# A change to a kernel

A Trainium2 kernel in Tile for eight cores. Each change is traced through the code before it is run; then its result is given, and at the end why.

## The inputs

From the reference program:

~~~python
D_MODEL = 1024
BATCH = 1
SEQ = 1024
DEPTH = 1
LRU_WIDTH = D_MODEL
LRU_HEADS = 8
LRU_HEAD_DIM = LRU_WIDTH // LRU_HEADS
LRU_C = 8.0
CONV_WIDTH = 4
DN_HEADS = 8
DN_HEAD_K = 128
DN_HEAD_V = 128
DN_KEY_DIM = DN_HEADS * DN_HEAD_K
DN_VALUE_DIM = DN_HEADS * DN_HEAD_V
DN_CONV_DIM = 2 * DN_KEY_DIM + DN_VALUE_DIM
CHUNK = 64
D_MIX = LRU_WIDTH + DN_VALUE_DIM
D_IN = 2 * LRU_WIDTH + DN_CONV_DIM + DN_VALUE_DIM + 2 * DN_HEADS
SPLITS = [LRU_WIDTH, 2 * LRU_WIDTH, 2 * LRU_WIDTH + DN_CONV_DIM,
          2 * LRU_WIDTH + DN_CONV_DIM + DN_VALUE_DIM,
          2 * LRU_WIDTH + DN_CONV_DIM + DN_VALUE_DIM + DN_HEADS]
EPS = 1e-6
kernel_name = "hymba_rglru_gated_deltanet_trunk"
_drawn_inputs = setup_float32
def setup_float32(seed: int = 0) -> dict:
    key = jax.random.key(0)
    ks = jax.random.split(key, 20)
    nrm = jax.random.normal
    L = DEPTH
    x = nrm(ks[0], (BATCH, SEQ, D_MODEL), jnp.float32)
    norm_w = 1.0 + 0.01 * nrm(ks[1], (L, D_MODEL), jnp.float32)
    w_in = nrm(ks[2], (L, D_MODEL, D_IN), jnp.float32) * D_MODEL ** -0.5
    lru_conv_w = nrm(ks[3], (L, CONV_WIDTH, LRU_WIDTH), jnp.float32) * CONV_WIDTH ** -0.5
    lru_conv_b = 0.01 * nrm(ks[4], (L, LRU_WIDTH), jnp.float32)
    lru_wa = nrm(ks[5], (L, LRU_HEADS, LRU_HEAD_DIM, LRU_HEAD_DIM), jnp.float32) * LRU_HEAD_DIM ** -0.5
    lru_ba = 0.01 * nrm(ks[6], (L, LRU_WIDTH), jnp.float32)
    lru_wx = nrm(ks[7], (L, LRU_HEADS, LRU_HEAD_DIM, LRU_HEAD_DIM), jnp.float32) * LRU_HEAD_DIM ** -0.5
    lru_bx = 0.01 * nrm(ks[8], (L, LRU_WIDTH), jnp.float32)
    a0 = jax.random.uniform(ks[9], (L, LRU_WIDTH), jnp.float32, 0.9, 0.999)
    s = a0 ** (1.0 / LRU_C)
    lru_lambda = jnp.log(s) - jnp.log1p(-s)
    lru_norm_w = 1.0 + 0.01 * nrm(ks[10], (L, LRU_WIDTH), jnp.float32)
    dn_conv_w = nrm(ks[11], (L, CONV_WIDTH, DN_CONV_DIM), jnp.float32) * CONV_WIDTH ** -0.5
    dn_A_log = jnp.log(jax.random.uniform(ks[12], (L, DN_HEADS), jnp.float32, 1.0, 16.0))
    dt = jnp.exp(jax.random.uniform(ks[13], (L, DN_HEADS), jnp.float32,
                                    float(np.log(1e-3)), float(np.log(1e-1))))
    dn_dt_bias = dt + jnp.log(-jnp.expm1(-dt))
    dn_norm_w = 1.0 + 0.01 * nrm(ks[14], (L, DN_HEAD_V), jnp.float32)
    w_out = nrm(ks[15], (L, D_MIX, D_MODEL), jnp.float32) * D_MIX ** -0.5
    final_norm_w = 1.0 + 0.01 * nrm(ks[16], (D_MODEL,), jnp.float32)
    return {"x": x, "norm_w": norm_w, "w_in": w_in, "lru_conv_w": lru_conv_w,
            "lru_conv_b": lru_conv_b, "lru_wa": lru_wa, "lru_ba": lru_ba, "lru_wx": lru_wx,
            "lru_bx": lru_bx, "lru_lambda": lru_lambda, "lru_norm_w": lru_norm_w,
            "dn_conv_w": dn_conv_w, "dn_A_log": dn_A_log, "dn_dt_bias": dn_dt_bias,
            "dn_norm_w": dn_norm_w, "w_out": w_out, "final_norm_w": final_norm_w}
def setup_float32(seed=0):
    import zlib
    import numpy as np
    out = dict(_drawn_inputs(seed))
    spreads = {}
    factors = {'norm_w': 18.871,
     'lru_ba': 64.0,
     'lru_bx': 61.613,
     'lru_norm_w': 200.0,
     'dn_norm_w': 200.0,
     'final_norm_w': 184.742,
     'lru_conv_b': 26.392}
    for name, (base, spread) in spreads.items():
        noise = np.random.default_rng([zlib.crc32(name.encode()), seed]).standard_normal(out[name].shape)
        drawn = base * np.exp(spread * noise) if base else spread * noise
        out[name] = __import__('jax').numpy.asarray(drawn.astype(out[name].dtype))
    for name, factor in factors.items():
        out[name] = (out[name] * factor).astype(out[name].dtype)
    return out
def setup_inputs():
    return {k: jnp.asarray(v).astype(jnp.bfloat16) for k, v in setup_float32(0).items()}
~~~

## The kernel

This version passes the check below.

~~~python
import math
import concourse.bass as bass
from concourse import mybir
BF = mybir.dt.bfloat16
F32 = mybir.dt.float32
A = mybir.AluOpType
AF = mybir.ActivationFunctionType
ET = mybir.EngineType
GRP = [list(range(8))]
CORES = ("core_a", "core_b", "hbm")
NOSYNC = mybir.DependencyInfo(mybir.DependencyClass.NoSync, mybir.DependencyReason.DATA)
SYNC = mybir.DependencyInfo(mybir.DependencyClass.Sync, mybir.DependencyReason.DATA)
def input_shard_spec():
    return {
        "lru_conv_w": (None, None, CORES),
        "lru_conv_b": (None, CORES),
        "lru_wa": (None, CORES, None, None),
        "lru_ba": (None, CORES),
        "lru_wx": (None, CORES, None, None),
        "lru_bx": (None, CORES),
        "lru_lambda": (None, CORES),
        "lru_norm_w": (None, CORES),
        "dn_A_log": (None, CORES),
        "dn_dt_bias": (None, CORES),
    }
def kernel(tc, ins, outs):
    nc = tc.nc
    V, S, T, G = nc.vector, nc.scalar, nc.tensor, nc.gpsimd
    pid = nc.partition_id()
    x = ins["x"][0]
    wv = ins["w_in"][0].rearrange("(k p) c -> p k c", p=128)
    wg = wv[:, :, 0:6144].rearrange("p k (g c) -> p k g c", g=6)
    out = outs[0][0]
    SETS = ["natural_log_exp_and_others", "exp_and_others", "silu_and_others", "natural_log_exp_and_others", "silu_and_others", "natural_log_exp_and_others"]
    phases = {i: [] for i in range(6)}
    def order(i, ph):
        for q in phases.get(ph, []):
            tc.add_manual_dep(i.ins, q.ins.name, NOSYNC, reason="table order")
    def table(ph):
        pre = S.preload_act_table_set(SETS[ph])
        order(pre, ph - 1)
        if ph:
            phases[ph - 1].append(pre)
    def act(ph, **kw):
        i = S.activation(**kw)
        if ph is not None:
            order(i, ph - 1)
            phases[ph].append(i)
        return i
    with (
        tc.sbuf_pool(name="sb", bufs=1) as sb,
        tc.psum_pool(name="pp", bufs=4) as pp,
        tc.psum_pool(name="pc", bufs=4) as pc_,
        nc.allow_non_contiguous_dma(reason="small parameter columns"),
        tc.manual_schedule(engines={ET.PE, ET.Activation, ET.DVE}),
    ):
        def ps(dt=F32, n=512):
            return pp.tile([128, n], dt, name="ps", tag="ps")
        def psc(dt=F32, n=512):
            return pc_.tile([128, n], dt, name="psc", tag="psc")
        def t_(shape, dt, name, tag=None):
            return sb.tile(shape, dt, name=name, tag=tag or name)
        def H(h, n=512):
            return slice(h * n, h * n + n)
        def c4(t):
            return t.rearrange("p (c t) -> p c t", t=128)
        table(0)
        xTp = [t_([128, 2, 1024], BF, "xT%d" % k, ("thr", "thi", "tu", "a2")[k]) for k in range(4)]
        xT = [xTp[k // 2][:, k % 2] for k in range(8)]
        for k in range(8):
            nc.sync.dma_start_transpose(out=xT[k], in_=x[:, k * 128:k * 128 + 128])
        wt = [t_([128, 8, 128], BF, "w%d" % g) for g in range(6)]
        def loadw(g, eng):
            return eng.dma_start(out=wt[g][:], in_=wg[:, :, g, bass.ds(pid * 128, 128)])
        nwc = t_([128, 8], BF, "nwc")
        wba = t_([128, 8, 16], BF, "wba")
        prw = t_([128, 128], BF, "prw")
        prm = t_([128, 2], BF, "prm")
        loadw(3, S)
        loadw(2, S)
        S.dma_start(out=wba[:], in_=wv[:, :, 6144:6160])
        G.dma_start(out=nwc[:], in_=ins["norm_w"][0].rearrange("(k p) -> p k", p=128))
        V.memset(prw[:], 0.0)
        ident = t_([128, 128], BF, "ident")
        G.memset(ident[:], 1.0)
        def sel(t, pattern, op, base, cm):
            G.affine_select(out=t, in_=t, pattern=pattern, compare_op=op, fill=0.0, base=base, channel_multiplier=cm)
        sel(ident[:], [[1, 128]], A.is_equal, 0, -1)
        ones = t_([128, 512], BF, "ones")
        V.memset(ones[:], 1.0)
        o1k = t_([128, 128], BF, "o1k")
        V.memset(o1k[:], 1.0 / 1024)
        cst = t_([128, 4], F32, "cst")
        V.memset(cst[:, 0:1], 1e-6)
        V.memset(cst[:, 1:2], 1.28e-10)
        V.memset(cst[:, 2:3], 1e-18)
        V.memset(cst[:, 3:4], math.log(0.5))
        ones32 = t_([128, 128], F32, "ones32")
        V.memset(ones32[:], 1.0)
        o128 = t_([128, 128], BF, "o128")
        V.memset(o128[:], 1.0 / 128)
        inv = t_([128, 64, 128], BF, "inv", "every")
        zt = [None] + [inv[:, 8 * (l - 1):8 * l] for l in range(1, 7)]
        X = inv[:, 48:56]
        XT = inv[:, 56:64]
        for l in range(1, 7):
            V.tensor_copy(out=zt[l], in_=ident[:].unsqueeze(1).to_broadcast([128, 8, 128]))
        for g in (1, 0, 2):
            G.dma_start(out=prw[10 + 4 * g:14 + 4 * g, :], in_=ins["dn_conv_w"][0][:, bass.ds(pid * 128 + g * 1024, 128)])
        for j, nm in enumerate(("dn_A_log", "dn_dt_bias")):
            G.dma_start(out=prm[:, j:j + 1], in_=ins[nm][0:1, 0:1].to_broadcast([128, 1]))
        G.dma_start(out=prw[0:4, :], in_=ins["lru_conv_w"][0])
        for r, nm in ((7, "lru_lambda"), (5, "lru_ba"), (6, "lru_bx"), (4, "lru_conv_b"), (8, "lru_norm_w"), (9, "dn_norm_w")):
            G.dma_start(out=prw[r:r + 1, :], in_=ins[nm][:, :])
        tri32 = t_([128, 128], F32, "tri32")
        G.memset(tri32[:], 1.0)
        sel(tri32[:], [[1, 128]], A.is_ge, 0, -1)
        mk2 = t_([128, 2, 128], BF, "mk2")
        G.memset(mk2[:], 1.0)
        sel(mk2[:, 0], [[1, 128]], A.is_gt, 0, -1)
        sel(mk2[:, 1], [[1, 128]], A.is_ge, 0, -1)
        lvm = t_([128, 7, 128], BF, "lvm")
        for l in range(7):
            b = 1 << l
            n = 64 // b
            m = lvm[:, l].rearrange("p (n o) -> p n o", o=2 * b)
            G.memset(lvm[:, l], 0.0)
            G.memset(m[:, :, b:2 * b], -1.0)
            sel(m, [[-2 * b, n], [0, 2 * b]], A.is_ge, 0, 1)
            sel(m, [[2 * b, n], [0, 2 * b]], A.is_ge, b - 1, -1)
        for g in (0, 4, 1, 5):
            loadw(g, nc.sync)
        xo = t_([128, 1024], BF, "xo")
        nc.sync.dma_start(out=xo[:], in_=x[bass.ds(pid * 128, 128), :])
        wa = t_([128, 2, 128], BF, "wa")
        nc.sync.dma_start(out=wa[:, 0], in_=ins["lru_wa"][0, 0])
        nc.sync.dma_start(out=wa[:, 1], in_=ins["lru_wx"][0, 0])
        wo = t_([128, 16, 1024], BF, "wo")
        wov = ins["w_out"][0].rearrange("(k p) d -> p k d", p=128)
        for i in range(4):
            nc.sync.dma_start(out=wo[:, 4 * i:4 * i + 4], in_=wov[:, 4 * i:4 * i + 4])
        fw = t_([128, 1024], BF, "fw")
        nc.sync.dma_start(out=fw[:], in_=ins["final_norm_w"][:].partition_broadcast(128))
        pending = []
        def later(fn):
            pending.append(fn)
        def flush(n=None):
            while pending:
                pending.pop(0)()
        queue = []
        def F(n):
            for _ in range(n):
                due, pending[:] = list(pending), []
                if queue:
                    try:
                        next(queue[0])
                    except StopIteration:
                        queue.pop(0)
                for fn in due:
                    fn()
        def drain(until):
            while until in queue:
                F(1)
        warm = psc()
        for i in range(14):
            T.matmul(warm[:], lhsT=o1k[:], rhs=ones[:], start=True, stop=True)
        nwf = t_([128, 8], F32, "nwf")
        V.tensor_copy(out=nwf[:], in_=nwc[:])
        hT = t_([128, 8, 1024], BF, "hT")
        sq = [t_([128, 1024], BF, "sq%d" % i) for i in range(3)]
        sa = sq[2]
        acck = [ps(), ps()]
        accq = [ps(), ps()]
        wb = t_([128, 8, 2], BF, "wb")
        vpid = V.partition_id()
        def mm(o, g, k, h):
            T.matmul(o[:], lhsT=wt[g][:, k], rhs=hT[:, k, H(h)], start=k == 0, stop=k == 7)
        for k in range(8):
            V.tensor_scalar(out=hT[:, k], in0=xT[k], scalar1=nwf[:, k:k + 1], scalar2=None, op0=A.mult)
            s = sq[k % 2] if k else sa
            for h in range(2) if k == 7 else (None,):
                c = H(h) if k == 7 else slice(0, 1024)
                act(None, out=s[:, c], in_=xT[k][:, c], func=AF.Square)
                if k:
                    V.tensor_tensor(out=sa[:, c], in0=sa[:, c], in1=s[:, c], op=A.add)
            for g, a_ in ((3, acck), (2, accq)):
                for h in range(2):
                    mm(a_[h], g, k, h)
            if k == 5:
                for j in range(2):
                    V.tensor_copy(out=wb[:, :, j:j + 1], in_=wba[:, :, bass.ds(vpid + 8 * j, 1)])
        rs = t_([128, 1024], F32, "rs")
        pss = [psc(), psc()]
        for h in range(2):
            T.matmul(pss[h][:], lhsT=o1k[:], rhs=sa[:, H(h)], start=True, stop=True)
        for h in range(2):
            act(0, out=rs[:, H(h)], in_=pss[h][:], func=AF.Ln, bias=cst[:, 0:1])
            act(0, out=rs[:, H(h)], in_=rs[:, H(h)], func=AF.Exp, scale=-0.5)
        pads = {}
        def evac(o, name, h, pad=3):
            if h == 0:
                pads[name] = t_([128, 1024 + pad], BF, "pad_" + name)
                if pad:
                    V.memset(pads[name][:, 0:pad], 0.0)
            V.tensor_tensor(out=pads[name][:, pad + h * 512:pad + h * 512 + 512], in0=o[:], in1=rs[:, H(h)], op=A.mult)
        def proj(g, name, pad=3):
            for h in range(2):
                o = ps()
                for k in range(8):
                    mm(o, g, k, h)
                    if k % 2:
                        if k == 7:
                            later(lambda o=o, h=h: evac(o, name, h, pad))
                        yield
        def conv1(name, d0, h, alloc):
            p = alloc()
            for j in range(4):
                T.matmul(p[:], lhsT=dg[:, d0 + j], rhs=pads[name][:, h * 512 + j:h * 512 + j + 512], start=j == 0, stop=j == 3)
            return p
        def conv(name, d0, fn):
            for h in range(2):
                p = ps()
                for j in range(4):
                    T.matmul(p[:], lhsT=dg[:, d0 + j], rhs=pads[name][:, h * 512 + j:h * 512 + j + 512], start=j == 0, stop=j == 3)
                    if j % 2:
                        if j == 3:
                            later(lambda p=p, h=h: fn(p, h))
                        yield
        ppr = psc(BF, 128)
        T.transpose(ppr[:], prw[:], ident[:])
        pf = t_([128, 24], F32, "pf")
        V.tensor_copy(out=pf[:, 0:22], in_=ppr[:, 0:22])
        V.tensor_copy(out=pf[:, 22:24], in_=prm[:])
        dg = t_([128, 16, 128], BF, "dg")
        for j in range(4):
            V.tensor_scalar(out=dg[:, j], in0=ident[:], scalar1=pf[:, 14 + j:15 + j], scalar2=0.5, op0=A.mult, op1=A.mult)
        for d, c in ((4, 10), (12, 0), (8, 18)):
            G.tensor_tensor(out=dg[:, d:d + 4], in0=ident[:].unsqueeze(1).to_broadcast([128, 4, 128]), in1=pf[:, c:c + 4].unsqueeze(2).to_broadcast([128, 4, 128]), op=A.mult)
        lam = t_([128, 4], F32, "lam")
        V.tensor_scalar(out=lam[:, 0:1], in0=pf[:, 7:8], scalar1=-1.0, scalar2=None, op0=A.mult)
        V.tensor_tensor(out=lam[:, 1:2], in0=lam[:, 0:1], in1=pf[:, 7:8], op=A.min)
        for h in range(2):
            evac(acck[h], "k", h)
        pb = psc()
        for c in range(8):
            for k in range(8):
                T.matmul(pb[:, 2 * c:2 * c + 2], lhsT=hT[:, k, c * 128:c * 128 + 128], rhs=wb[:, k], start=k == 0, stop=k == 7)
        for c in range(8):
            T.matmul(pb[:, 16 + c:17 + c], lhsT=rs[0:1, c * 128:c * 128 + 128], rhs=ones32[0:1, 0:1], start=True, stop=True)
        ck = [conv1("k", 0, h, psc) for h in range(2)]
        tk = t_([128, 20, 8], F32, "tk")
        beta, sp, ab, g_, gc, e1, e2, el, s1, nk, ssk, gl, half, rt, be, al = (tk[:, i] for i in range(16))
        V.memset(half, 0.5)
        V.tensor_copy(out=rt, in_=pb[:, 16:24])
        ba = pb[:, 0:16].rearrange("p (c t) -> p t c", t=2)
        V.tensor_tensor(out=al, in0=ba[:, 1], in1=rt, op=A.mult)
        nea = t_([128, 1], F32, "nea")
        act(0, out=nea[:], in_=pf[:, 22:23], func=AF.Exp)
        act(0, out=lam[:, 1:2], in_=lam[:, 1:2], func=AF.Exp)
        act(0, out=lam[:, 1:2], in_=lam[:, 1:2], func=AF.Ln, bias=1.0)
        V.tensor_scalar(out=sp, in0=al, scalar1=pf[:, 23:24], scalar2=None, op0=A.add)
        V.scalar_tensor_tensor(out=ab, in0=sp, scalar=-1.0, in1=sp, op0=A.mult, op1=A.min)
        act(0, out=ab, in_=ab, func=AF.Exp)
        act(0, out=ab, in_=ab, func=AF.Ln, bias=1.0)
        V.tensor_tensor(out=be, in0=ba[:, 0], in1=rt, op=A.mult)
        V.tensor_scalar(out=beta, in0=be, scalar1=-1.0, scalar2=80.0, op0=A.mult, op1=A.min)
        evac(accq[0], "q", 0)
        table(1)
        V.scalar_tensor_tensor(out=sp, in0=sp, scalar=0.0, in1=ab, op0=A.max, op1=A.add)
        V.tensor_scalar(out=g_, in0=sp, scalar1=nea[:], scalar2=-1.0, op0=A.mult, op1=A.mult)
        evac(accq[1], "q", 1)
        px_ = proj(0, "x")
        queue.append(px_)
        F(1)
        pgc = psc()
        T.matmul(pgc[:, 0:8], lhsT=tri32[:], rhs=g_, start=True, stop=True)
        T.matmul(pgc[:, 8:16], lhsT=ones32[:], rhs=g_, start=True, stop=True)
        pg = [None, None]
        dif = t_([128, 8, 128], F32, "dif", "f4a")
        dec = t_([128, 8, 128], BF, "dec")
        dm = t_([128, 8, 2, 128], BF, "dm")
        V.tensor_copy(out=gc, in_=pgc[:, 0:8])
        V.tensor_copy(out=gl, in_=pgc[:, 8:16])
        F(1)
        pg[0] = psc()
        for c in range(4):
            T.matmul(pg[0][:, c * 128:c * 128 + 128], lhsT=g_[:, c:c + 1].to_broadcast([128, 128]), rhs=tri32[:], start=True, stop=True)
        qkv = t_([128, 8, 3, 128], BF, "qkv")
        thk = t_([128, 1024], F32, "thk", "f4c")
        ksq = t_([128, 8, 128], BF, "ksq", "hsq")
        act(1, out=beta, in_=beta, func=AF.Exp)
        act(1, out=thk[:, H(0)], in_=ck[0][:], func=AF.Tanh)
        act(1, out=thk[:, H(1)], in_=ck[1][:], func=AF.Tanh)
        V.scalar_tensor_tensor(out=qkv[:, 0:4, 0], in0=c4(thk[:, H(0)]), scalar=1.0, in1=c4(ck[0][:]), op0=A.add, op1=A.mult)
        V.tensor_tensor(out=ksq[:, 0:4], in0=qkv[:, 0:4, 0], in1=qkv[:, 0:4, 0], op=A.mult)
        F(1)
        for c in range(4):
            V.tensor_scalar(out=dif[:, c], in0=pg[0][:, c * 128:c * 128 + 128], scalar1=gc[:, c:c + 1], scalar2=0.0, op0=A.subtract, op1=A.min)
        act(1, out=dec[:, 0:4], in_=dif[:, 0:4], func=AF.Exp)
        V.scalar_tensor_tensor(out=qkv[:, 4:8, 0], in0=c4(thk[:, H(1)]), scalar=1.0, in1=c4(ck[1][:]), op0=A.add, op1=A.mult)
        pg[1] = psc()
        for c in range(4):
            T.matmul(pg[1][:, c * 128:c * 128 + 128], lhsT=g_[:, 4 + c:5 + c].to_broadcast([128, 128]), rhs=tri32[:], start=True, stop=True)
        for c in range(4):
            act(None, out=dif[:, 4 + c], in_=pg[1][:, c * 128:c * 128 + 128], func=AF.Relu, scale=-1.0, bias=gc[:, 4 + c:5 + c])
        act(1, out=dec[:, 4:8], in_=dif[:, 4:8], func=AF.Exp, scale=-1.0)
        V.tensor_tensor(out=ksq[:, 4:8], in0=qkv[:, 4:8, 0], in1=qkv[:, 4:8, 0], op=A.mult)
        V.tensor_scalar(out=beta, in0=beta, scalar1=1.0, scalar2=None, op0=A.add)
        V.reciprocal(out=beta, in_=beta)
        V.tensor_tensor(out=dm[:, 0:4, 0], in0=dec[:, 0:4], in1=mk2[:, 0:1].to_broadcast([128, 4, 128]), op=A.mult)
        na = t_([128, 2, 8, 128], BF, "na")
        pk = [None, None]
        pkk = [None, None]
        for h in range(2):
            cs = slice(4 * h, 4 * h + 4)
            pk[h] = psc()
            for c in range(4 * h, 4 * h + 4):
                T.matmul(pk[h][:, c:c + 1], lhsT=ksq[:, c], rhs=ones[:, 0:1], start=True, stop=True)
            pkk[h] = psc()
            for c in range(4):
                T.matmul(pkk[h][:, c * 128:c * 128 + 128], lhsT=qkv[:, 4 * h + c, 0], rhs=qkv[:, 4 * h + c, 0], start=True, stop=True)
            V.tensor_scalar(out=ssk[:, cs], in0=pk[h][:, cs], scalar1=1e-6, scalar2=None, op0=A.add)
            V.reciprocal(out=s1[:, cs], in_=ssk[:, cs])
            V.tensor_tensor(out=s1[:, cs], in0=s1[:, cs], in1=beta[:, cs], op=A.mult)
            if h == 0:
                F(2)
        V.tensor_tensor(out=dm[:, 4:8, 0], in0=dec[:, 4:8], in1=mk2[:, 0:1].to_broadcast([128, 4, 128]), op=A.mult)
        G.tensor_tensor(out=nk, in0=ssk, in1=half, op=A.pow)
        for h in range(2):
            hh = slice(4 * h, 4 * h + 4)
            G.tensor_tensor(out=dm[:, hh, 1], in0=dec[:, hh], in1=mk2[:, 1:2].to_broadcast([128, 4, 128]), op=A.mult)
        def naev(v, h, p, eng):
            for c in range(4):
                cc_ = 4 * h + c
                if eng is V:
                    V.scalar_tensor_tensor(out=na[:, v, cc_], in0=p[:, c * 128:c * 128 + 128], scalar=s1[:, cc_:cc_ + 1], in1=dm[:, cc_, v], op0=A.mult, op1=A.mult)
                else:
                    act(None, out=na[:, v, cc_], in_=p[:, c * 128:c * 128 + 128], func=AF.Copy, scale=s1[:, cc_:cc_ + 1])
            if eng is S:
                hh = slice(4 * h, 4 * h + 4)
                V.tensor_tensor(out=na[:, v, hh], in0=na[:, v, hh], in1=dm[:, hh, v], op=A.mult)
        idb = ident[:].unsqueeze(1).to_broadcast([128, 4, 128])
        NL = [t_([128, 8, 128], BF, "NL%d" % l, "NL%d" % (l % 4)) for l in range(7)]
        def mask(l, h, eng):
            hh = slice(4 * h, 4 * h + 4)
            eng.tensor_tensor(out=NL[l][:, hh], in0=na[:, 0, hh], in1=lvm[:, l:l + 1].to_broadcast([128, 4, 128]), op=A.mult)
        def first(h):
            c0 = 4 * h
            pz = psc()
            for c in range(4):
                T.matmul(pz[:, c * 128:c * 128 + 128], lhsT=NL[0][:, c0 + c], rhs=ident[:], start=True, stop=False)
                T.matmul(pz[:, c * 128:c * 128 + 128], lhsT=ident[:], rhs=ident[:], start=False, stop=True)
            V.tensor_tensor(out=XT[:, c0:c0 + 4], in0=NL[0][:, c0:c0 + 4], in1=idb, op=A.add)
            S.copy(out=X[:, c0:c0 + 4], in_=c4(pz[:]))
        def geo(l):
            b = 1 << l
            n = 64 // b
            def part(t, c, odd, m=1):
                return t[:, c:c + m].rearrange("p c (n e o) -> p c n e o", e=2, o=b)[:, :, :, odd, :]
            def pv(t):
                return t[:, 0:256].rearrange("p (c n o) -> p c n o", c=4, o=b)
            return b, n, part, pv
        def zstep(l, h):
            b, n, part, pv = geo(l)
            c0 = 4 * h
            pz = psc()
            for c in range(4):
                T.matmul(pv(pz)[:, c], lhsT=NL[l][:, c0 + c], rhs=part(X, c0 + c, 0)[:, 0], start=True, stop=True)
            ide = ident[:].rearrange("p (n e o) -> p n e o", e=2, o=b)[:, :, 0, :].unsqueeze(1).to_broadcast([128, 4, n, b])
            V.tensor_tensor(out=part(zt[l], c0, 0, 4), in0=pv(pz), in1=ide, op=A.add)
        def pstep(l, h):
            b, n, part, pv = geo(l)
            c0 = 4 * h
            z = zt[l]
            if l < 6:
                px = psc()
                for c in range(4):
                    T.matmul(pv(px)[:, c], lhsT=XT[:, c0 + c], rhs=part(z, c0 + c, 0)[:, 0], start=True, stop=True)
                S.copy(out=part(X, c0, 0, 4), in_=pv(px))
            pxt = psc()
            for c in range(4):
                T.matmul(pv(pxt)[:, c], lhsT=z[:, c0 + c], rhs=part(XT, c0 + c, 1)[:, 0], start=True, stop=True)
            if h:
                V.tensor_copy(out=part(XT, c0, 1, 4), in_=pv(pxt))
            else:
                S.copy(out=part(XT, c0, 1, 4), in_=pv(pxt))
        kg = t_([128, 8, 2, 128], BF, "kg")
        ak = t_([128, 8, 128], BF, "ak")
        qg = t_([128, 8, 128], BF, "qg")
        egB = t_([128, 1024], BF, "egB")
        xc = t_([128, 1024], BF, "xc")
        thr = t_([128, 1024], F32, "thr")
        thi = t_([128, 1024], F32, "thi")
        tu = t_([128, 1024], F32, "tu")
        hb = t_([128, 2], F32, "hb")
        def bcol(t, h):
            return t[:, 4 * h:4 * h + 4].unsqueeze(2).to_broadcast([128, 4, 128])
        def silu_to(slot):
            def fn(p, h):
                act(2, out=qkv[:, 4 * h:4 * h + 4, slot], in_=c4(p[:]), func=AF.Silu)
            return fn
        def xcf(p, h):
            act(None, out=xc[:, H(h)], in_=p[:], func=AF.Identity, bias=pf[:, 4:5])
        def kq():
            for h in range(2):
                p = ps()
                for c in range(4):
                    T.matmul(p[:, c * 128:c * 128 + 128], lhsT=qkv[:, 4 * h + c, 0], rhs=qkv[:, 4 * h + c, 1], start=True, stop=True)
                later(lambda p=p, h=h: naev(1, h, p, S if h else V))
                yield
        def ktrans():
            for h in range(2):
                p = ps(BF, 512)
                for c in range(4):
                    T.transpose(p[:, c * 128:c * 128 + 128], qkv[:, 4 * h + c, 0], ident[:])
                def ev(p=p, h=h):
                    V.tensor_tensor(out=kg[:, 4 * h:4 * h + 4, 0], in0=c4(p[:]), in1=bcol(e1, h), op=A.mult)
                    V.tensor_tensor(out=ak[:, 4 * h:4 * h + 4], in0=c4(p[:]), in1=bcol(e2, h), op=A.mult)
                later(ev)
                yield
        def vtrans():
            for h in range(2):
                p = ps(BF, 512)
                for c in range(4):
                    T.transpose(p[:, c * 128:c * 128 + 128], qkv[:, 4 * h + c, 2], ident[:])
                later(lambda p=p, h=h: V.tensor_tensor(out=kg[:, 4 * h:4 * h + 4, 1], in0=c4(p[:]), in1=bcol(nk, h), op=A.mult))
                yield
        def lamcols():
            V.scalar_tensor_tensor(out=lam[:, 0:1], in0=lam[:, 0:1], scalar=0.0, in1=lam[:, 1:2], op0=A.max, op1=A.add)
            V.tensor_scalar(out=lam[:, 1:2], in0=lam[:, 0:1], scalar1=-4.0, scalar2=None, op0=A.mult)
            V.tensor_scalar(out=lam[:, 2:3], in0=lam[:, 0:1], scalar1=-8.0, scalar2=None, op0=A.mult)
            V.tensor_scalar(out=lam[:, 3:4], in0=lam[:, 0:1], scalar1=4.0, scalar2=None, op0=A.mult)
            V.tensor_scalar(out=hb[:], in0=pf[:, 5:7], scalar1=0.5, scalar2=None, op0=A.mult)
        def gates():
            for h in range(2):
                for w_, th in ((0, thr), (1, thi)):
                    p = ps()
                    T.matmul(p[:], lhsT=wa[:, w_], rhs=xc[:, H(h)], start=True, stop=True)
                    later(lambda p=p, w_=w_, th=th, h=h: act(2, out=th[:, H(h)], in_=p[:], func=AF.Tanh, scale=0.5, bias=hb[:, w_:w_ + 1]))
                    if w_ == 0:
                        later(lambda h=h: act(2, out=tu[:, H(h)], in_=thr[:, H(h)], func=AF.Tanh, scale=lam[:, 3:4], bias=lam[:, 3:4]))
                yield
        naev(0, 0, pkk[0], V)
        mask(0, 0, V)
        first(0)
        naev(0, 1, pkk[1], S)
        mask(1, 0, V)
        mask(2, 0, G)
        F(2)
        for h in range(2):
            act(1, out=egB[:, H(h)], in_=pg[h][:], func=AF.Exp)
        act(1, out=e1, in_=gc, func=AF.Exp)
        act(1, out=el, in_=gl, func=AF.Exp)
        V.tensor_tensor(out=e2, in0=gl, in1=gc, op=A.subtract)
        act(1, out=e2, in_=e2, func=AF.Exp)
        table(2)
        mask(0, 1, V)
        first(1)
        mask(1, 1, V)
        mask(2, 1, G)
        for l in range(3, 7):
            for h in range(2):
                mask(l, h, G)
        V.tensor_tensor(out=e2, in0=e2, in1=s1, op=A.mult)
        lamcols()
        queue += [conv("q", 4, silu_to(1)), proj(4, "v"), conv("x", 12, xcf), kq(), conv("v", 8, silu_to(2)), gates(), ktrans(), vtrans()]
        last = queue[-1]
        zlp, zdp = proj(1, "l", 0), proj(5, "d", 0)
        queue += [zlp, zdp]
        for l in range(1, 7):
            zstep(l, 0)
            if l > 1:
                pstep(l - 1, 1)
            F(1)
            pstep(l, 0)
            zstep(l, 1)
            F(2)
        pstep(6, 1)
        drain(last)
        G.tensor_tensor(out=qg[:], in0=qkv[:, :, 1], in1=c4(egB[:]), op=A.mult)
        F(1)
        av = t_([128, 1024], F32, "av", "f4c")
        a2 = t_([128, 1024], F32, "a2")
        hl = t_([128, 1024], F32, "hl")
        hsq = t_([128, 1024], BF, "hsq")
        rl = t_([128, 1024], F32, "rl", "f4a")
        yl = t_([128, 1024], BF, "yl")
        zs = {}
        def norm_mm(sqs, h):
            p = psc()
            for i, s_ in enumerate(sqs):
                T.matmul(p[:], lhsT=o128[:], rhs=s_[:, H(h)], start=i == 0, stop=i == len(sqs) - 1)
            return p
        def rln(ph, rs_, p, h, bias):
            act(ph, out=rs_[:, H(h)], in_=p[:], func=AF.Ln, bias=bias)
            act(ph, out=rs_[:, H(h)], in_=rs_[:, H(h)], func=AF.Exp, scale=-0.5)
        def lru():
            table(3)
            for h in range(2):
                act(3, out=a2[:, H(h)], in_=thr[:, H(h)], func=AF.Exp, scale=lam[:, 2:3], bias=lam[:, 2:3])
                V.scalar_tensor_tensor(out=thi[:, H(h)], in0=thi[:, H(h)], scalar=1.0, in1=xc[:, H(h)], op0=A.add, op1=A.mult)
                yield
                V.scalar_tensor_tensor(out=tu[:, H(h)], in0=a2[:, H(h)], scalar=1.0, in1=tu[:, H(h)], op0=A.add, op1=A.mult)
                act(3, out=av[:, H(h)], in_=thr[:, H(h)], func=AF.Exp, scale=lam[:, 1:2], bias=lam[:, 1:2])
                yield
            for h in range(2):
                act(3, out=tu[:, H(h)], in_=tu[:, H(h)], func=AF.Ln, bias=cst[:, 2:3])
                act(3, out=tu[:, H(h)], in_=tu[:, H(h)], func=AF.Exp, scale=0.5, bias=cst[:, 3:4])
                yield
            for h in range(2):
                V.tensor_tensor(out=thi[:, H(h)], in0=thi[:, H(h)], in1=tu[:, H(h)], op=A.mult)
                V.tensor_tensor_scan(out=hl[:, H(h)], data0=av[:, H(h)], data1=thi[:, H(h)], initial=0.0 if h == 0 else hl[:, 511:512], op0=A.mult, op1=A.add)
                yield
            for h in range(2):
                act(None, out=hsq[:, H(h)], in_=hl[:, H(h)], func=AF.Square)
                yield
            for h in range(2):
                rln(3, rl, norm_mm([hsq], h), h, cst[:, 0:1])
                yield
            for h in range(2):
                V.scalar_tensor_tensor(out=yl[:, H(h)], in0=hl[:, H(h)], scalar=pf[:, 8:9], in1=rl[:, H(h)], op0=A.mult, op1=A.mult)
                yield
            while True:
                yield
        lru_ = lru()
        def L(n):
            for _ in range(n):
                next(lru_)
        wu = t_([128, 8, 2, 128], BF, "wu")
        mt = t_([128, 8, 128], BF, "mt")
        q2 = t_([128, 8, 128], BF, "q2")
        def wuf(h):
            for c2 in range(2):
                p = psc()
                for u in range(2):
                    c = 4 * h + 2 * c2 + u
                    T.matmul(p[:, u * 256:u * 256 + 256], lhsT=XT[:, c], rhs=kg[:, c], start=True, stop=True)
                S.copy(out=wu[:, 4 * h + 2 * c2:4 * h + 2 * c2 + 2], in_=p[:].rearrange("p (c a t) -> p c a t", c=2, a=2))
        def mtf(h):
            pm = psc()
            pq = psc()
            for c in range(4):
                T.matmul(pm[:, c * 128:c * 128 + 128], lhsT=wu[:, 4 * h + c, 0], rhs=ak[:, 4 * h + c], start=True, stop=True)
            for c in range(4):
                V.scalar_tensor_tensor(out=mt[:, 4 * h + c], in0=ident[:], scalar=el[:, 4 * h + c:4 * h + c + 1], in1=pm[:, c * 128:c * 128 + 128], op0=A.mult, op1=A.subtract)
            for c in range(4):
                T.matmul(pq[:, c * 128:c * 128 + 128], lhsT=wu[:, 4 * h + c, 0], rhs=na[:, 1, 4 * h + c], start=True, stop=True)
            V.tensor_tensor(out=q2[:, 4 * h:4 * h + 4], in0=qg[:, 4 * h:4 * h + 4], in1=c4(pq[:]), op=A.subtract)
        wuf(0)
        F(1)
        wuf(1)
        L(1)
        mtf(0)
        F(2)
        L(1)
        mtf(1)
        F(1)
        L(1)
        st = t_([128, 8, 128], BF, "st")
        po = [None, None]
        def out_c(c):
            if c % 4 == 0:
                po[c // 4] = psc()
            o_ = po[c // 4][:, (c % 4) * 128:(c % 4) * 128 + 128]
            T.matmul(o_, lhsT=wu[:, c, 1], rhs=na[:, 1, c], start=True, stop=c == 0)
            if c:
                T.matmul(o_, lhsT=st[:, c], rhs=q2[:, c], start=False, stop=True)
        for c in range(8):
            if c < 7:
                p = psc()
                T.matmul(p[:, 0:128], lhsT=ak[:, c], rhs=wu[:, c, 1], start=True, stop=c == 0)
                if c:
                    T.matmul(p[:, 0:128], lhsT=mt[:, c], rhs=st[:, c], start=False, stop=True)
                S.copy(out=st[:, c + 1], in_=p[:, 0:128])
            if c:
                out_c(c - 1)
            F(2)
            L(1)
        out_c(7)
        drain(zdp)
        L(14)
        flush()
        table(4)
        qsq = t_([128, 8, 128], BF, "qsq")
        osq = t_([128, 1024], BF, "osq")
        zl = t_([128, 1024], BF, "zl")
        zd = t_([128, 1024], BF, "zd")
        for h in range(2):
            act(4, out=zl[:, H(h)], in_=pads["l"][:, H(h)], func=AF.Silu)
            V.tensor_tensor(out=yl[:, H(h)], in0=yl[:, H(h)], in1=zl[:, H(h)], op=A.mult)
        for h in range(2):
            act(4, out=zd[:, H(h)], in_=pads["d"][:, H(h)], func=AF.Silu)
        table(5)
        act(None, out=qsq[:], in_=qkv[:, :, 1], func=AF.Square, scale=0.128)
        for h in range(2):
            act(None, out=osq[:, H(h)], in_=po[h][:], func=AF.Square)
        ylr = t_([128, 8, 128], BF, "ylr", "sq1")
        ydr = t_([128, 8, 128], BF, "ydr", "sq2")
        def a2a(dst, src):
            with tc.collective(replica_groups=GRP, shared_outs=[dst[:]], sems=1) as cc:
                (rv,) = cc.sems
                inc = cc.remote_dma_broadcast_einops(dst[:], src[:].rearrange("p (s t) -> p s t", s=8), remote_sem=rv, rearrange="R p S t -> S p R t")
                cc.wait_inc(rv, inc, acquire=[dst[:]])
        a2a(ylr, yl)
        rd = t_([128, 1024], F32, "rd", "f4b")
        yd = t_([128, 1024], BF, "yd")
        qsf = qsq[:].rearrange("p c t -> p (c t)")
        for h in range(2):
            rln(5, rd, norm_mm([osq, qsf], h), h, cst[:, 1:2])
            V.scalar_tensor_tensor(out=yd[:, H(h)], in0=po[h][:], scalar=pf[:, 9:10], in1=rd[:, H(h)], op0=A.mult, op1=A.mult)
            V.tensor_tensor(out=yd[:, H(h)], in0=yd[:, H(h)], in1=zd[:, H(h)], op=A.mult)
        a2a(ydr, yd)
        hr = t_([128, 1024], F32, "hr", "f4a")
        fo = [ps(), ps()]
        for src, o in ((ylr, 0), (ydr, 8)):
            for h in range(2):
                for r in range(8):
                    T.matmul(fo[h][:], lhsT=src[:, r], rhs=wo[:, o + r, H(h)], start=o + r == 0, stop=o + r == 15)
        junk = t_([128, 1024], BF, "junk", "osq")
        fs = t_([128, 4], F32, "fs")
        for h in range(2):
            V.tensor_tensor(out=hr[:, H(h)], in0=fo[h][:], in1=xo[:, H(h)], op=A.add)
            act(None, out=junk[:, H(h)], in_=hr[:, H(h)], func=AF.Square, accum_out=fs[:, h:h + 1])
        V.tensor_tensor(out=fs[:, 2:3], in0=fs[:, 0:1], in1=fs[:, 1:2], op=A.add)
        act(5, out=fs[:, 3:4], in_=fs[:, 2:3], func=AF.Ln, scale=1.0 / 1024, bias=cst[:, 0:1])
        act(5, out=fs[:, 3:4], in_=fs[:, 3:4], func=AF.Exp, scale=-0.5)
        mine = t_([128, 1024], BF, "mine", "yl")
        V.scalar_tensor_tensor(out=mine[:], in0=hr[:], scalar=fs[:, 3:4], in1=fw[:], op0=A.mult, op1=A.mult)
        every = t_([128, 8, 1024], BF, "every_t", "every")
        with tc.collective(replica_groups=GRP, shared_outs=[every[:]], sems=1) as cc:
            (rv,) = cc.sems
            inc = cc.remote_dma_broadcast_einops(every[:], mine[:], remote_sem=rv, repeat="R p f -> S p R f")
            cc.wait_inc(rv, inc, acquire=[every[:]])
        nc.sync.dma_start(out=out.rearrange("(r p) f -> p r f", p=128), in_=every[:])
~~~

## The check

Each version is built for the chip and then run in the instruction-level simulator with its race detector on. The run must end, and the outputs must be finite and agree with the reference within bounds. A version can fail by a data race, a semaphore race, a deadlock, NaN or inf, wrong values, a read of memory that it has not written, or a refusal by the build. The simulator fills memory that was never written with NaN and refuses most reads of bytes that still belong to an earlier tile. Tile gives a tile its slot at its first write; tiles of one tag take their slots in the order in which the code first writes them, while other ready work may be reordered; a deadlock over slots is found when the kernel is built.

## Change 1, to the kernel above

~~~diff
--- before.py
+++ after.py
@@ -1,6 +1,7 @@
 import math
 import concourse.bass as bass
 from concourse import mybir
+from concourse.replica_groups import get_cc_xor_peer_info
 BF = mybir.dt.bfloat16
 F32 = mybir.dt.float32
 A = mybir.AluOpType
@@ -27,6 +28,7 @@
     nc = tc.nc
     V, S, T, G = nc.vector, nc.scalar, nc.tensor, nc.gpsimd
     pid = nc.partition_id()
+    spid = nc.sync.partition_id()
     x = ins["x"][0]
     wv = ins["w_in"][0].rearrange("(k p) c -> p k c", p=128)
     wg = wv[:, :, 0:6144].rearrange("p k (g c) -> p k g c", g=6)
@@ -629,6 +631,12 @@
         every = t_([128, 8, 1024], BF, "every_t", "every")
         with tc.collective(replica_groups=GRP, shared_outs=[every[:]], sems=1) as cc:
             (rv,) = cc.sems
-            inc = cc.remote_dma_broadcast_einops(every[:], mine[:], remote_sem=rv, repeat="R p f -> S p R f")
-            cc.wait_inc(rv, inc, acquire=[every[:]])
-        nc.sync.dma_start(out=out.rearrange("(r p) f -> p r f", p=128), in_=every[:])
+            total = sum(get_cc_xor_peer_info(r, r).peer_dma_mask.bit_count() for r in range(8))
+            for arm in tc.SwitchCoreId([ET.Pool], n=128):
+                r = arm.logical % 8
+                to = get_cc_xor_peer_info(arm.logical, r)
+                cc.remote_dma(every[:, r], mine[:], remote_sem=rv, pid=to.peer_pid, routing_id=to.peer_routing_id, dma_engine_mask=to.peer_dma_mask)
+                if r == 0:
+                    cc.wait_inc(rv, total, acquire=[every[:]])
+        with tc.If(spid == 0):
+            nc.sync.dma_start(out=out.rearrange("(r p) f -> p r f", p=128), in_=every[:])
~~~

### Trace

1. The diff, hunk by hunk.
 - Import: adds `get_cc_xor_peer_info`, a build-time helper. No buffer.
 - Top of `kernel`: adds `spid = nc.sync.partition_id()`, a core-id value for the SP queue next to the existing `pid`.
 - Last collective, send: one `remote_dma_broadcast_einops` of `mine` into `every` becomes 128 arms of `tc.SwitchCoreId([ET.Pool], n=128)`, each with one `cc.remote_dma(every[:, r], mine[:], ...)`. It touches `every` [128, 8, 1024] (tag `every`, shared with `inv`), `mine` [128, 1024] (tag `yl`) and semaphore `rv`.
 - Last collective, wait: `cc.wait_inc(rv, inc, ...)` on every core becomes `cc.wait_inc(rv, total, ...)` only where `r == 0`.
 - Output: the `nc.sync.dma_start` from `every` to `out` moves inside `with tc.If(spid == 0)`.

2. Who sends to whom. The helper's body is left out; its name and its two arguments give a peer by xor. Arm 0: `r = 0`, peer 0 ^ 0 = 0. Arm 1: `r = 1`, peer 1 ^ 1 = 0. Arm 5: 5 ^ 5 = 0. Arm 7: 7 ^ 7 = 0. Arm 9, if it could run: `r = 1`, 9 ^ 1 = 8, the first core of that group of eight. Under this reading every core sends to its group's first core. The guard `if r == 0` selects that same core, so sender and waiter agree. If the second argument were a peer id instead, arm 5 would send to core 5 itself and core 0 would get one eighth of its rows. The word xor and the wait on core 0 speak for the first reading.

3. Destination slices. Core r writes `every[:, r]`, [128, 1024] bf16, 2048 bytes per partition. The source `mine[:]` has the same shape. On core 0 the eight slices are r = 0 ... 7 at byte offsets 0, 2048, ..., 14336, ending at 16384, which is the whole tile. No two senders overlap. The old form `repeat="R p f -> S p R f"` also put sender R in the middle dimension, so row block r of `out.rearrange("(r p) f -> p r f", p=128)` still gets core r's 128 rows. Core r computed those rows from `xo`, loaded at `pid * 128`. The placement is unchanged.

4. Semaphore count. `total` sums the bit counts of the masks for `get_cc_xor_peer_info(r, r)`, r = 0 to 7. The arms of cores 0 to 7 call `get_cc_xor_peer_info(arm.logical, r)` with `arm.logical` equal to r, the same eight calls, and pass the same masks to `remote_dma`. The Trainium skill's DMA page says each participating engine's last descriptor is a strongly ordered +1 that lands only after that engine's data. If a masked remote DMA adds one per selected engine, the eight DMAs add exactly `total`. Whether `remote_dma` adds one per mask bit is settled in code that is left out. The expression uses the very masks handed over, so nothing printed contradicts it.

5. Can `rv` be met early by a subset? All eight senders add to the single `rv` of core 0. A wait for less than the full sum could be met by different increments. Here the threshold is the full sum, so no proper subset reaches it, and arrival order does not matter. On cores 1 to 7 nothing adds to `rv` and nothing waits on it. The semaphore is new to this collective (`sems=1`), so the two earlier collectives' increments do not enter the count.

6. Hang? Core 0 waits for its own send as well. In arm 0 the order is `cc.remote_dma`, then `cc.wait_inc`, so its own send is issued before the wait. Cores 1 to 7 send without waiting for any arrival of this last collective's rows. Nothing in their path needs core 0 to have received any of these rows. All eight must enter the collective, and they do: `tc.collective` stands outside the switch. No cycle appears.

7. Are the bytes of `every` on core 0 free when a remote write lands? `every` shares its slot with `inv`, whose last readers are the matmuls in `wuf` with `lhsT=XT[:, c]`. Core 3 could run ahead of core 0. The collective still declares `shared_outs=[every[:]]` with all of `GRP`, so the whole tile is announced by each receiver as before. Also, core 3 cannot have finished its final matmuls without core 0's `yd`, sent by `a2a(ydr, yd)`. On core 0 `yd` is computed from `po`, which comes from `wu` through `out_c`, which comes from `wuf`. The old readers therefore precede that send by data alone.

8. Is `mine` written before it is sent, and held until read? `V.scalar_tensor_tensor(out=mine[:], ...)` precedes the collective, and `mine[:]` is the named source of each `remote_dma`. The arms sit on Pool, and the wait for DVE's write is Tile's to place. The tag `yl` gets no later tile, so nothing reuses the slot while a send is in flight. The operands are SBUF tiles, which a DMA may read and write.

9. Core 0's read of `every`. The output DMA runs on SP, while the wait is on Pool inside the switch. The arm carries `acquire=[every[:]]`, the marker that the passing form used to order the same SP read. Tile tracks the tile's writers and the acquire across the switch, and SP has to wait for Pool's block. On cores 1 to 7 Pool reaches the block's end without the wait, but the read is skipped by `tc.If(spid == 0)`, so no unwritten `every` bytes are read there. Could the arms for logical 8, 16, ... disturb this? They are alternatives to arm 0, and one core runs only one.

10. The condition. `spid` comes from `nc.sync`, and the block contains only an SP instruction. `V.partition_id()` is used for `vpid` on another engine in the same way. Only core 0 takes the branch, the core that received all the rows.

11. Output on cores 1 to 7. They no longer write `out`. Before, all eight wrote the full result. If each core's copy is compared, seven are unwritten and the run fails certainly. If the result is taken from the first core, or `out` is one tensor, core 0's write covers all 1024 rows. The deciding line, how the outputs are collected, is left out. The check speaks of outputs agreeing with the reference and not of eight copies.

12. Arithmetic is untouched up to `mine`, and bf16 rows are copied without a cast. Space: no new tile is allocated.

13. Weighing. The riskiest new access is SP's read of `every` on core 0 after eight independent remote writes. It is closed by `cc.wait_inc(rv, total, acquire=[every[:]])` with `total` the full sum of the masks used. These points remain outside the printed code: the helper's choice of peer, the increment per mask bit and the copies on cores 1 to 7. A wrong increment would hang core 0 or release it early; unwritten copies would show as NaN. The send pattern, the sum, the guarded wait and the guarded store all agree on core 0, and no printed line breaks. The forecast is a pass, with moderate confidence.

Verdict before the run: it passes the check (chance of passing: 66 in 100).

### Result

The version passed the check.

## Why change 1 passed

A near version read memory that it had not written, or went out of bounds:

~~~text
concourse.bass_interp.WorkerFailure: Worker process crashed during simulation: 2 (exit code 1), 3 (exit code 1), 4 (exit code 1), 5 (exit code 1), 7 (exit code 1)
Worker 2 raised RuntimeError: Attempt to read data for sbuf tensor every_t_1196 (id: 97) accessed memory that's potentially conflicting with
- inv_156 (line 63, id: 26)
(The other workers' errors are in this exception's `raised`, and on stderr.)
~~~

From that version to this one:

~~~diff
--- before.py
+++ after.py
@@ -29,4 +29,5 @@
     V, S, T, G = nc.vector, nc.scalar, nc.tensor, nc.gpsimd
     pid = nc.partition_id()
+    spid = nc.sync.partition_id()
     x = ins["x"][0]
     wv = ins["w_in"][0].rearrange("(k p) c -> p k c", p=128)
@@ -638,3 +639,4 @@
                 if r == 0:
                     cc.wait_inc(rv, total, acquire=[every[:]])
-        nc.sync.dma_start(out=out.rearrange("(r p) f -> p r f", p=128), in_=every[:])
+        with tc.If(spid == 0):
+            nc.sync.dma_start(out=out.rearrange("(r p) f -> p r f", p=128), in_=every[:])
~~~

After the change only one core receives into `every`: arm `r` sends `every[:, r]` to `get_cc_xor_peer_info(arm.logical, r)`, by the xor in its name likely the group's first core. The wait is announced only under `if r == 0`. The easiest break is the output DMA, which reads all of `every` after the switch. On the other seven cores none of those sends lands in the buffer.

In the near version that DMA stood bare, so every core issued it. Workers 2, 3, 4, 5 and 7 stopped. Worker 2's message says that its read of `every_t` met bytes potentially belonging to `inv`, the earlier tile under tag `every`. The rule comes from the check: most reads of bytes that still belong to an earlier tile are refused, this DMA's among them.

`with tc.If(spid == 0):` removes that read on every core except the one with id 0. There `cc.wait_inc(rv, total, acquire=[every[:]])` makes later reads of `every` wait for the count (settled fact). The read after the join therefore waits for `total`, the sum over the masks that the eight arms pass. Core 0's single store covers all eight row blocks of `out`.

On a chip. No chip run of this version is shown, and a pass in the simulator leaves that open.

The trace in hindsight. The forecast was right. Step 9 decided it: the read is skipped where `every` was not filled, and acquired on core 0.

Step 6 reasons falsely from "so its own send is issued before the wait"; that the count includes core 0's own send is true. By the settled fact `wait_inc` executes nothing and holds no engine, so here it would not hold core 0's own send. Step 9 is false in "the wait is on Pool inside the switch" and "SP has to wait for Pool's block": the later SP read itself waits for the count, through `acquire`. Step 5 is false in "On cores 1 to 7 nothing adds to `rv` and nothing waits on it": where arms announce different totals the join pads the smaller ones up to the largest, and every announced count is waited for at the end of the kernel.

Steps 2 and 4 rested on left-out helper code, step 11 on left-out output collection. The pass settles for the simulator that the count is met and that core 0's store suffices.

To carry over. When a broadcast to all cores becomes a gather to one, check that every later read of the receive buffer is confined to the receiving core, and that this core's acquire count sums all senders.
